# A change to a kernel

A Trainium2 kernel in Tile. Each change is traced through the code before it is run; then its result is given, and at the end why.

## The inputs

From the reference program:

~~~python
D_MODEL = 1024
BATCH = 1
SEQ = 512
DEPTH = 2
WINDOWS = (128, 512, 2048)
DILATIONS = (1, 4, 16)
N_GROUPS = 3
HEADS_PER_GROUP = 8
HEAD_DIM = 128
N_ATTN_HEADS = N_GROUPS * HEADS_PER_GROUP
ATTN_OUT_WIDTH = HEADS_PER_GROUP * HEAD_DIM
QKV_WIDTH = N_GROUPS * 3 * HEADS_PER_GROUP * HEAD_DIM
NUM_BUCKETS = 32
MAX_DISTANCE = 2048
LRU_WIDTH = D_MODEL
LRU_BLOCKS = 4
LRU_BLOCK_WIDTH = LRU_WIDTH // LRU_BLOCKS
LRU_CONV_WIDTH = 4
LRU_C = 8.0
D_FF = 3 * D_MODEL
FFN_CONV_WIDTH = 3
RMS_EPS = 1e-6
NEG_INF = -1e30
N_ATTN_LAYERS = (DEPTH + 1) // 2
N_LRU_LAYERS = DEPTH // 2
kernel_name = "hybrid_dilated_attn_rglru_convffn"
_drawn_inputs = setup_inputs
def setup_inputs(seed: int = 0) -> dict:
    key = jax.random.key(seed)
    ks = jax.random.split(key, 32)
    f32 = jnp.float32
    nrm = lambda k, shape, s: jax.random.normal(k, shape, f32) * s
    gain = lambda k: 1.0 + 0.05 * jax.random.normal(k, (DEPTH, D_MODEL), f32)
    a_target = jax.random.uniform(ks[20], (N_LRU_LAYERS, LRU_WIDTH), f32, 0.9, 0.999)
    p = a_target ** (1.0 / LRU_C)
    lam = jnp.log(p) - jnp.log1p(-p)
    return {
        "x": nrm(ks[0], (BATCH, SEQ, D_MODEL), 1.0),
        "norm_mix_pre": gain(ks[1]),
        "norm_mix_post": gain(ks[2]),
        "norm_ffn_pre": gain(ks[3]),
        "norm_ffn_post": gain(ks[4]),
        "rel_bias": nrm(ks[5], (NUM_BUCKETS, N_ATTN_HEADS), 0.5),
        "attn_w_qkv": nrm(ks[6], (N_ATTN_LAYERS, D_MODEL, QKV_WIDTH), D_MODEL ** -0.5),
        "attn_w_o": nrm(ks[7], (N_ATTN_LAYERS, ATTN_OUT_WIDTH, D_MODEL), ATTN_OUT_WIDTH ** -0.5),
        "lru_w_in": nrm(ks[8], (N_LRU_LAYERS, D_MODEL, 2 * LRU_WIDTH), D_MODEL ** -0.5),
        "lru_conv_w": nrm(ks[9], (N_LRU_LAYERS, LRU_CONV_WIDTH, LRU_WIDTH), LRU_CONV_WIDTH ** -0.5),
        "lru_conv_b": nrm(ks[10], (N_LRU_LAYERS, LRU_WIDTH), 0.02),
        "lru_ga_w": nrm(ks[11], (N_LRU_LAYERS, LRU_BLOCKS, LRU_BLOCK_WIDTH, LRU_BLOCK_WIDTH), LRU_BLOCK_WIDTH ** -0.5),
        "lru_ga_b": nrm(ks[12], (N_LRU_LAYERS, LRU_BLOCKS, LRU_BLOCK_WIDTH), 0.02),
        "lru_gx_w": nrm(ks[13], (N_LRU_LAYERS, LRU_BLOCKS, LRU_BLOCK_WIDTH, LRU_BLOCK_WIDTH), LRU_BLOCK_WIDTH ** -0.5),
        "lru_gx_b": nrm(ks[14], (N_LRU_LAYERS, LRU_BLOCKS, LRU_BLOCK_WIDTH), 0.02),
        "lru_lambda": lam,
        "lru_w_out": nrm(ks[15], (N_LRU_LAYERS, LRU_WIDTH, D_MODEL), LRU_WIDTH ** -0.5),
        "ffn_w_up": nrm(ks[16], (DEPTH, D_MODEL, 2 * D_FF), D_MODEL ** -0.5),
        "ffn_conv_w": nrm(ks[17], (DEPTH, FFN_CONV_WIDTH, 2 * D_FF), FFN_CONV_WIDTH ** -0.5),
        "ffn_conv_b": nrm(ks[18], (DEPTH, 2 * D_FF), 0.02),
        "ffn_w_down": nrm(ks[19], (DEPTH, D_FF, D_MODEL), D_FF ** -0.5),
    }
def setup_inputs(seed=0):
    import zlib
    import numpy as np
    out = dict(_drawn_inputs(seed))
    spreads = {}
    factors = {'lru_ga_b': 28.589, 'lru_gx_b': 8.0}
    for name, (base, spread) in spreads.items():
        noise = np.random.default_rng([zlib.crc32(name.encode()), seed]).standard_normal(out[name].shape)
        drawn = base * np.exp(spread * noise) if base else spread * noise
        out[name] = __import__('jax').numpy.asarray(drawn.astype(out[name].dtype))
    for name, factor in factors.items():
        out[name] = (out[name] * factor).astype(out[name].dtype)
    return out
~~~

## The kernel

This version passes the check below. Parts that the changes do not touch are left out, as marked.

~~~python
import math
from contextlib import ExitStack
import numpy as np
import concourse.bass as bass
import concourse.tile as tile
from concourse import mybir
from concourse.masks import make_identity
from concourse._compat import with_exitstack
F32 = mybir.dt.float32
F32R = mybir.dt.float32r
I32 = mybir.dt.int32
AF = mybir.ActivationFunctionType
ALU = mybir.AluOpType
AX = mybir.AxisListType
P = 128
S = 512
D = 1024
KD = D // P
HEADS = 8
HD = 128
D_FF = 3 * D
EPS = 1e-6
NEG = -1e30
BUCKETS = 32
MAX_DISTANCE = 2048
SCALE = HD**-0.5
TOE = 384
W_UNITS = 8
RAW_BUFS = 3
GEN_BUFS = 28
TOE_BUFS = 2
CP_PAD = 8
WARM = 14
SHORT_ORDER = [
    ([0, 1], [0, 1, 2]), ([0], [3]), ([2, 3], [0]), ([1], [3]), ([2, 3], [1]), ([2], [2, 3]), ([3], [2, 3]),
]
def _bucket(dist):
    max_exact = BUCKETS // 2
    d = np.maximum(dist, 1).astype(np.float64)
    large = max_exact + (
        np.log(d / max_exact) / np.log(MAX_DISTANCE / max_exact) * (BUCKETS - max_exact)
    ).astype(np.int32)
    large = np.minimum(large, BUCKETS - 1)
    return np.where(dist < max_exact, dist, large).astype(np.int32)
# ... lines 45 to 48 left out
    rows = [
        np.where((n0 >= 0) & (n0 <= 128), _bucket(np.clip(n0, 0, 128)), BUCKETS),
        np.where((n1 >= 0) & (n1 <= 127), _bucket(np.clip(n1, 0, 127) * 4), BUCKETS),
        np.where((n1 >= 0) & (n1 <= 127) & (n1 % 4 == 0), _bucket(np.clip(n1, 0, 127) // 4 * 16), BUCKETS),
    ]
# ... lines 54 to 60 left out
    block = (p[:, None] // 32 == np.arange(4)[None, :]).astype(np.float32)
# ... lines 62 to 93 left out
):
    nc = tc.nc
    ctx.enter_context(tc.manual_schedule())
    cp = ctx.enter_context(tc.tile_pool(name="cp", bufs=1))
    twice = cp.tile([P, CP_PAD], F32, tag="pad", name="pad")
    htp = ctx.enter_context(tc.tile_pool(name="htp", bufs=1))
    wp = ctx.enter_context(tc.tile_pool(name="wp", bufs=W_UNITS))
    gp = ctx.enter_context(tc.tile_pool(name="gp", bufs=GEN_BUFS))
    sp = ctx.enter_context(tc.tile_pool(name="sp", bufs=8))
    pp = ctx.enter_context(tc.tile_pool(name="pp", bufs=8, space=bass.MemoryType.PSUM))
    dp = ctx.enter_context(tc.tile_pool(name="dp", bufs=1, space=bass.MemoryType.DRAM))
    uid = [0]
    def nm(s):
        uid[0] += 1
        return f"{s}{uid[0]}"
    def gen(dt=F32, s="g"):
        return gp.tile([P, 512], dt, tag="g", name=nm(s))
    def psum(s="ps"):
        return pp.tile([P, 512], F32, tag="ps", name=nm(s))
    def small(cols, s="s"):
        return sp.tile([P, cols], F32, tag=f"s{cols}", name=nm(s))
    mm = nc.tensor.matmul
    ident = cp.tile([P, P], F32, tag="ident", name="ident")
    make_identity(nc, ident)
    x_sb = cp.tile([P, 4, D], F32, tag="x_sb", name="x_sb")
    def gain(src, layer, eng=nc.gpsimd):
        g = cp.tile([P, D], F32, tag="gain", name=nm("gain"), bufs=2)
        row = src[layer]
        eng.dma_start(g, bass.AP(tensor=row.tensor, offset=row.offset, ap=[[0, P], [1, D]]))
        return g
    def split(hi, lo, raw):
        nc.scalar.activation(hi, raw, AF.Copy)
        nc.vector.tensor_tensor(lo, raw, hi.bitcast(F32), op=ALU.subtract)
    plan = []
    state = {"dma": 0, "cv": 0, "live": 0, "next": 0, "hold": False}
    raws, units, pieces = {}, {}, []
    sides, first_tiles = [], []
    def parts_of(kind, raw):
        if kind == "feat":
            return [raw[:, :, m * P : (m + 1) * P] for m in range(2)]
        if kind == "value":
            return [raw[:, 2 * i : 2 * i + 2, :] for i in range(2)]
        if kind == "rows":
            return [raw[:, i : i + 1, :] for i in range(2)]
        return [raw]
    def pump(limit=2):
        for _ in range(limit):
            i = state["cv"]
            if not pieces and i < state["dma"]:
                pieces.extend((i, j, u) for j, u in enumerate(parts_of(plan[i][0], raws.pop(i))))
                state["cv"] += 1
            if pieces and state["live"] < W_UNITS:
                i, j, raw = pieces.pop(0)
                hi, lo = (
                    wp.tile([P] + list(raw.shape[1:]), F32R, tag=t, name=nm("w" + t)) for t in ("hi", "lo")
                )
                h = raw.shape[1] // 2
                cuts = [(slice(None), slice(0, h)), (slice(None), slice(h, 2 * h))]
                if raw.shape[1] == 1:
                    cuts = [(slice(None), slice(0, 1), slice(n, n + 512)) for n in (0, 512)]
                for c in cuts:
                    split(hi[c], lo[c], raw[c])
                units[i, j] = (hi, lo)
                state["live"] += 1
            while not pieces and state["dma"] < len(plan) and state["dma"] - state["cv"] < RAW_BUFS:
                load()
    def load():
        i = state["dma"]
        kind, kd, cols, srcs = plan[i]
        raw = wp.tile([P, kd, cols], F32, tag="raw", name=nm("raw"), bufs=RAW_BUFS)
        at = 0
        for src, n in srcs:
            if i < 2:
                for k in (0, 2):
                    nc.sync.dma_start(raw[:, k : k + 2, :], src[:, k : k + 2, :])
            else:
                nc.sync.dma_start(raw[:, :, at : at + n] if kind == "value" else raw[:, at : at + n, :], src)
            at += n
        raws[i] = raw
        state["dma"] += 1
    def chunk():
        i = state["next"]
        state["next"] += 1
        return i
    def take(i, j):
        while (i, j) not in units:
            before = state["live"]
            pump(1)
            assert before != state["live"]
        return units[i, j]
    def done(n=1):
        state["live"] -= n
    def side(steps, delay=1):
        sides.append([delay, steps])
    def tick():
        for s in list(sides):
            s[0] -= 1
            if s[0] <= 0:
                try:
                    s[0] = next(s[1])
                except StopIteration:
                    sides.remove(s)
        if not state["hold"]:
            pump(1 if state["live"] >= W_UNITS - 2 else 2)
    def drain():
        while sides:
            tick()
    def w_cols(w, c0):
        plan.append(("feat", KD, 256, [(w[:, c0 : c0 + 256].rearrange("(k p) c -> p k c", p=P), KD)]))
    def w_value(w, *cuts):
        for i in range(2):
            rows = w[i * 512 : (i + 1) * 512, :]
            plan.append(
                ("value", 4, 512, [(rows[:, c0 : c0 + n].rearrange("(k p) c -> p k c", p=P), n) for c0, n in cuts])
            )
    def w_rows(w, r0):
        plan.append(("rows", 2, D, [(w[r0 : r0 + 256, :].rearrange("(k p) c -> p k c", p=P), 2)]))
    PASSES = [(0, 0), (0, 1), (1, 0)]
    def mm3(dst, l, r, start, stop):
        for n, (a, b) in enumerate(PASSES):
            mm(dst, l[a], r[b], start=start and n == 0, stop=stop and n == 2)
    def rms(parts, before=None, after=None):
        ss, b, v, y, q = small(2), small(1), small(1), small(1), small(1)
        for i, h in enumerate(parts):
# ... lines 218 to 231 left out
    def root_table():
        one = small(1)
        nc.scalar.activation(one, ident[:, 0:1], AF.Sqrt)
    def halves(ap):
        return [ap[:, 0:512], ap[:, 512:1024]]
    def new_hT():
        return tuple(htp.tile([P, KD, S], F32R, tag=f"hT{i}", name=nm(f"hT{i}")) for i in range(2))
    def prenorm(t, hT, g, wait):
        xh, gh = halves(x_sb[:, t, :]), halves(g)
        xs = [gen(s="xs") for _ in range(2)]
        def gained(i):
            nc.vector.tensor_tensor(xs[i], xh[i], gh[i], op=ALU.mult)
        y, q = rms(xh, lambda: gained(0), lambda: gained(1))
        for i in range(2):
            nc.vector.tensor_scalar(xs[i], xs[i], y, q, op0=ALU.mult, op1=ALU.mult)
        yield wait
        transposed(t, xs, hT)
    def transposed(t, xs, hT, parts=(0, 1)):
        for i in parts:
            ps = psum("tr")
# ... lines 252 to 256 left out
            nc.scalar.activation(hi, ps3, AF.Copy)
            nc.vector.tensor_tensor(lo, ps3, hi.bitcast(F32), op=ALU.subtract)
    def first_norm(tiles, g):
        n = len(tiles)
        ss, b, v, y, q = (small(2)[:, :n] for _ in range(5))
        s1 = small(2)[:, :n]
        xs = {t: [gen(s="xs") for _ in range(2)] for t in tiles}
        for j, t in enumerate(tiles):
            for i, h in enumerate(halves(x_sb[:, t, :])):
                acc = (ss, s1)[i][:, j : j + 1]
                junk = gen(s="junk")
                if t == 0 and i:
                    nc.vector.tensor_tensor_reduce(
                        junk, h, h, scale=1.0, scalar=0.0, op0=ALU.mult, op1=ALU.add, accum_out=acc
                    )
                else:
                    nc.scalar.activation(junk, h, AF.Square, accum_out=acc)
        nc.vector.tensor_scalar(b, ss, -0.5 / D, -0.5 * EPS, op0=ALU.mult, op1=ALU.add)
        yield xs
        nc.vector.scalar_tensor_tensor(v, s1, -0.5 / D, b, op0=ALU.mult, op1=ALU.add)
        nc.scalar.activation(y, v, AF.Sqrt, scale=-2.0)
        nc.vector.reciprocal(y, y)
        if n == 1:
            nc.vector.scalar_tensor_tensor(q, y, v, y, op0=ALU.mult, op1=ALU.mult)
        else:
            nc.vector.tensor_tensor(q, y, v, op=ALU.mult)
            nc.vector.tensor_tensor(q, q, y, op=ALU.mult)
        nc.vector.scalar_tensor_tensor(y, q, 1.5, y, op0=ALU.add, op1=ALU.mult)
        for j, t in enumerate(tiles):
            for i, h in enumerate(halves(x_sb[:, t, :])):
                nc.vector.scalar_tensor_tensor(
                    xs[t][i], h, y[:, j : j + 1], halves(g)[i], op0=ALU.mult, op1=ALU.mult
                )
        yield xs
    def postnorm(t, banks, g, final):
        xh, gh = halves(x_sb[:, t, :]), halves(g)
        u = [gen(s="post") for _ in range(2)]
        def gained(i):
            nc.vector.tensor_tensor(u[i], banks[i], gh[i], op=ALU.mult)
        y, q = rms(banks, lambda: gained(0), lambda: gained(1))
        nc.vector.tensor_tensor(y, y, q, op=ALU.mult)
        for i in range(2):
            nc.vector.scalar_tensor_tensor(xh[i], u[i], y, xh[i], op0=ALU.mult, op1=ALU.add)
            if final:
                nc.sync.dma_start(out[0, t * P : (t + 1) * P, i * 512 : (i + 1) * 512], xh[i])
    def norms(t, banks, post_g, pre_g, hT):
        state["hold"] = t >= 2
        postnorm(t, banks, post_g, hT is None)
        if hT is not None:
            yield from prenorm(t, hT, pre_g, 3 if t == 3 else 4)
        if t == 3:
            state["hold"] = False
    def feat(W, hT, dst, n0, n1):
        for k in range(KD):
            mm3(
                dst[:, n0:n1],
                [w[:, k, :] for w in W],
                [h[:, k, n0:n1] for h in hT],
                k == 0,
                k == KD - 1,
            )
    def feat_tiles(n, hT, sink, halves=False):
        if halves:
            ids = [chunk() for _ in range(n)]
            W = {}
            banks = [psum() for _ in range(2 * n)]
            for hf in range(2):
                for j in range(2 * n):
                    if not hf:
                        W[j] = take(ids[j // 2], j % 2)
                    feat(W[j], hT, banks[j], hf * 256, hf * 256 + 256)
                    if hf:
                        done()
                        sink(j, banks[j])
                    tick()
            return
        for c in range(n):
            i = chunk()
            for m in range(2):
                ps = psum()
                feat(take(i, m), hT, ps, 0, S)
                done()
                sink(2 * c + m, ps)
                tick()
    def rows_proj(nchunks, act, order, post, pre):
        A = {}
        seq = []
        for _, cs in order:
            seq += [k for c in cs for k in (2 * c, 2 * c + 1) if k not in seq]
        def prep(n):
            for k in seq[:n]:
                if k not in A:
                    A[k] = act(k)
        def run():
            return rows_run(nchunks, A, prep, seq, order, post, pre)
        return prep, run
    def rows_run(nchunks, A, prep, seq, order, post, pre):
        post_g = gain(*post)
        pre_g, hT = (gain(*pre), new_hT()) if pre is not None else (None, None)
        W, banks = {}, {}
        left = {}
        uses = {k: 8 for k in range(2 * nchunks)}
        root_table()
        for tiles, chunks in order:
            for c in chunks:
                if c not in W:
                    i = chunk()
                    W[c] = (i, 0), (i, 1)
                last = len(tiles) == 1
                if last:
                    prep(seq.index(2 * c) + 4)
                    loop = [[(tiles[0], i, kk) for i in range(2) for kk in range(2)]]
                else:
                    loop = [[(t, i, kk) for t in tiles for i in range(2)] for kk in range(2)]
                for n, part in enumerate(loop):
                    prep(seq.index(2 * c + n) + 3)
                    for t, i, kk in part:
                        k = 2 * c + kk
                        if t not in banks:
                            banks[t] = [psum("acc"), psum("acc")]
                            left[t] = [2 * nchunks, 2 * nchunks]
                        mm3(
                            banks[t][i],
                            [a[:, t * P : (t + 1) * P] for a in A[k]],
                            [v[:, 0, i * 512 : (i + 1) * 512] for v in take(*W[c][kk])],
                            left[t][i] == 2 * nchunks,
                            left[t][i] == 1,
                        )
                        left[t][i] -= 1
                        uses[k] -= 1
                        if not uses[k]:
                            done()
                    for t in tiles:
                        if left[t] == [0, 0]:
                            side(norms(t, banks[t], post_g, pre_g, hT))
                    tick()
        return hT
    def act_split(srcs):
        def f(k):
            hi, lo = gen(F32R, "ahi"), gen(F32R, "alo")
            split(hi, lo, srcs[k])
            return hi, lo
        return f
    def columns(parts):
        n = sum(c for _, c in parts)
        st = gen(s="st")
        at = 0
        for src, c in parts:
            nc.gpsimd.dma_start(st[at : at + c, :P], src)
            at += c
        ps = psum("cols")
        nc.tensor.transpose(ps[:, :n], st[:n, :P], ident[:n, :n])
        res = cp.tile([P, n], F32, tag=f"cols{n}", name=nm("cols"), bufs=4 if n == 96 else 1)
        nc.vector.tensor_copy(res, ps[:, :n])
        return res
    ffn_cols, lru_cols = {}, []
    def feature_columns():
# ... lines 414 to 421 left out
        c8 = cp.tile([P, 8], F32, tag="c8", name="c8")
# ... lines 423 to 438 left out
        for layer in range(2):
# ... lines 440 to 443 left out
            yield 1
    def ffn(layer, hT, post, pre):
        ca, cc = ffn_cols[layer]
        def conv(ps, j):
# ... lines 448 to 456 left out
        gv = []
        def sink(b, ps, j):
            m = b % 2
            if b < 2:
                u = conv(ps, 2 * j + m)
                nc.scalar.activation(u, u, AF.Gelu_apprx_tanh)
                gv.append(u)
            else:
                u = conv(ps, 24 + 2 * j + m)
                nc.vector.tensor_tensor(gv[2 * j + m], gv[2 * j + m], u, op=ALU.mult)
        order = [([0, 1, 2, 3], range(9)), ([0], range(9, 12)), ([1], range(9, 12))]
        order += [([2, 3], [9]), ([2], [10, 11]), ([3], [10, 11])]
        prep, run = rows_proj(12, act_split(gv), order, post, pre)
# ... lines 470 to 474 left out
    def attention(hT, post, pre):
        e_sb = gen(s="e")
        back = cp.tile([P, P], F32, tag="back", name="back")
        res2 = cp.tile([P, 8], F32, tag="res", name="res")
        res, block = res2[:, 0:4], res2[:, 4:8]
        rowv = [dp.tile([8, TOE], F32, name=f"rowv{g}") for g in range(3)]
        skew = [dp.tile([8, P, TOE], F32, name=f"skew{g}") for g in range(3)]
        def biases():
            rb = cp.tile([BUCKETS + 1, 24], F32, tag="rb", name="rb")
            nc.gpsimd.memset(rb, NEG)
            nc.gpsimd.dma_start(rb[:BUCKETS, :], rel_bias)
            ohs = [gen(s="oh") for _ in range(3)]
            for g in range(3):
                nc.gpsimd.dma_start(ohs[g][: BUCKETS + 1, :TOE], c_onehot[:, g, :])
            yield 1
            for g in range(3):
                bv = gen(s="bv")
                ps = psum("bv")
                mm(ps[:8, :TOE], rb[:, g * 8 : (g + 1) * 8], ohs[g][: BUCKETS + 1, :TOE], start=True, stop=True)
                nc.vector.tensor_copy(bv[:8, :TOE], ps[:8, :TOE])
                nc.gpsimd.dma_start(rowv[g], bv[:8, :TOE])
                nc.gpsimd.dma_start(
                    skew[g],
                    bass.AP(tensor=rowv[g].tensor, offset=rowv[g].offset, ap=[[TOE, 8], [0, P], [1, TOE]]),
                )
                yield 3
            nc.gpsimd.dma_start(e_sb, c_e.rearrange("p a u -> p (a u)"))
            nc.gpsimd.dma_start(back, c_back)
            nc.gpsimd.dma_start(res2, c_res)
            yield 1
            yield from feature_columns()
        def toeplitz(dst, g, h, n):
            o = skew[g].offset + h * P * TOE + 127
            nc.gpsimd.dma_start(dst, bass.AP(tensor=skew[g].tensor, offset=o, ap=[[TOE - 1, P], [1, n]]))
        vrows = []
        st0 = cp.tile([P, 4, 2, 8], F32, tag="st0", name="st0")
        o0 = []
        def qk(ps, scale, permute):
            o = gen(s="qk")
            dst = o.rearrange("p (r u) -> p r u", r=4) if permute else o
            src = ps.rearrange("p (u r) -> p r u", r=4) if permute else ps
            if scale is not None:
                nc.scalar.activation(dst, src, AF.Copy, scale=scale)
            else:
                nc.vector.tensor_copy(dst, src)
            return o
        def values(vs, permute, midway=None):
            if permute:
                vd = dp.tile([S, 512], F32, name=f"vrows{len(vrows)}")
                vrows.append(vd)
            ids = [chunk(), chunk()]
            banks = {}
            begin = first_tiles[0] if first_tiles else None
            for t in range(4):
                if begin and t < 2:
                    begin(t)
                banks[t] = psum("v")
                for u in range(4):
                    W = take(ids[u // 2], u % 2)
                    steps = [(k, a, b) for k in (2 * u, 2 * u + 1) for a, b in PASSES]
                    if begin and t == 0:
                        steps.sort(key=lambda s: PASSES.index(s[1:]))
                    for k, a, b in steps:
                        mm(
                            banks[t],
                            hT[a][:, k, t * P : (t + 1) * P],
                            W[b][:, k % 2, :],
                            start=(k, a, b) == (0, 0, 0),
                            stop=(k, a, b) == (KD - 1, 1, 0),
                        )
                    if t == 3 and u % 2:
                        done(2)
                if begin and t == 0:
                    continue
                if begin and t == 1:
                    begin(2)
                for u in (0, 1) if begin and t == 1 else (t,):
                    o = gen(s="v")
                    nc.scalar.activation(o, banks[u], AF.Copy)
                    if permute:
                        nc.sync.dma_start(vd[u * P : (u + 1) * P, :], o)
                    else:
                        vs.append(o)
                if t == 3 and permute:
                    by_residue(vd, vs)
                if midway and t == 1:
                    midway()
                tick()
        def by_residue(vd, vs):
            for r in range(4):
                o = gen(s="vp")
                nc.sync.dma_start(o, vd.rearrange("(u r) c -> r u c", r=4)[r])
                vs.append(o)
        def qk_sink(q, k, permute):
            def f(b, ps):
                (q if b % 4 < 2 else k).append(qk(ps, SCALE if b % 4 < 2 else None, permute))
            return f
        def vtile(vs, t, part):
            return vs[t][:, part * P : (part + 1) * P]
        def scores(dst, ps, bias, mx):
            nc.vector.tensor_tensor_reduce(
                dst, ps, bias, scale=1.0, scalar=3 * NEG, op0=ALU.add, op1=ALU.max, accum_out=mx
            )
        def local(h, hh, q, k, v):
            T = gp.tile([P, 256], F32, tag="toe", name=nm("toe"), bufs=TOE_BUFS)
            toeplitz(T, 0, h, 256)
            L = [gen(s="L") for _ in range(2)]
# ... lines 582 to 618 left out
            for a in range(4):
                js = [1] if a == 0 else [0, 1]
                for j in js:
                    mm(po[:, a * P : (a + 1) * P], pts[a, j], vtile(v, a - 1 + j, h % 4), start=j == js[0], stop=j == 1)
            o = gen(s="o0")
            nc.scalar.activation(o, po, AF.Copy)
            o0.append(o)
        def strided(h, hh, qks, v):
            st1 = st1_box[0]
            mx = small(12)
            Ls = []
            for gi, (q, k) in enumerate(qks):
                T = gp.tile([P, 256], F32, tag="toe", name=nm("toe"), bufs=TOE_BUFS)
                toeplitz(T[:, :P], gi + 1, h, P)
                ps = psum("S")
                for r in range(4):
                    c = slice(r * P, (r + 1) * P)
                    mm(ps[:, c], q[hh][:, c], k[hh][:, c], start=True, stop=True)
                L = gen(s="L")
                for r in range(4):
                    c = slice(r * P, (r + 1) * P)
                    scores(L[:, c], ps[:, c], T[:, :P], mx[:, 4 * gi + r : 4 * gi + r + 1])
                Ls.append(L)
            M, nM, c0, den, s12 = small(4), small(4), small(4), small(4), small(8)
            nc.vector.tensor_tensor(M, mx[:, 0:4], mx[:, 4:8], op=ALU.max)
            nc.vector.tensor_tensor(M, M, st1[:, 0, h, :], op=ALU.max)
            nc.vector.tensor_scalar(nM, M, -1.0, None, op0=ALU.mult)
            nc.vector.tensor_tensor(c0, st1[:, 0, h, :], M, op=ALU.subtract)
            nc.scalar.activation(c0, c0, AF.Exp)
            for gi, L in enumerate(Ls):
                for r in range(4):
                    c = slice(r * P, (r + 1) * P)
# ... lines 651 to 683 left out
                res.unsqueeze(1).to_broadcast([P, 4, 4]), op=ALU.mult,
            )
            nc.vector.tensor_reduce(cn, cm.rearrange("p (a r) -> p a r", a=4), axis=AX.X, op=ALU.add)
            o3 = o0[h].rearrange("p (a c) -> p a c", a=4)
            nc.vector.tensor_tensor(o3, o3, cn.unsqueeze(2).to_broadcast([P, 4, P]), op=ALU.mult)
            yield 4
            po = psum("O")
            for r in range(4):
                c = slice(r * P, (r + 1) * P)
                for gi in range(2):
                    mm(po[:, c], vtile(v, r, 2 * gi + hh), pts[gi][:, c], start=gi == 0, stop=gi == 1)
            pt0 = psum("OT")
            for a in range(4):
                c = slice(a * P, (a + 1) * P)
                nc.tensor.transpose(pt0[:, c], o0[h][:, c], ident)
            o = gen(s="oT")
            nc.scalar.activation(o.rearrange("p (u r) -> p r u", r=4), po.rearrange("p (r u) -> p r u", r=4), AF.Copy)
            nc.vector.tensor_tensor(o, o, pt0, op=ALU.add)
            oT[h] = o
        st1_box, oT = [], {}
        def regroup():
            sel = gen(s="sel")
            nc.vector.tensor_tensor(
                sel[:, :256].rearrange("p (m r) -> p m r", r=4),
                st0.rearrange("p a s h -> p (a s h)").unsqueeze(2).to_broadcast([P, 64, 4]),
                res.unsqueeze(1).to_broadcast([P, 64, 4]),
                op=ALU.mult,
            )
            yield 1
            pst = psum("st")
            for a in range(4):
                mm(pst[:, :64], e_sb[:, a * P : (a + 1) * P], sel[:, a * 64 : (a + 1) * 64], start=a == 0, stop=a == 3)
            st1 = cp.tile([P, 2, 8, 4], F32, tag="st1", name="st1")
            nc.vector.tensor_copy(st1.rearrange("p s h r -> p (s h r)"), pst[:, :64])
            st1_box.append(st1)
        build = biases()
        next(build)
        for hp in range(4):
            q, k = [], []
            if hp % 2 == 0:
                v = []
                values(v, False)
            if hp == 0:
                first_tiles.clear()
                side(build)
            feat_tiles(2, hT, qk_sink(q, k, False))
            for hh in range(2):
                side(local(2 * hp + hh, hh, q, k, v), 1 + hh)
        side(regroup(), 4)
        prep, run = rows_proj(4, act_split(oT), SHORT_ORDER, post, pre)
        for hp in range(4):
            qs, ks, v = [], [], []
            feat_tiles(4, hT, qk_sink(qs, ks, True))
            both = [(qs[2 * g : 2 * g + 2], ks[2 * g : 2 * g + 2]) for g in range(2)]
            for hh in range(2):
                side(strided(2 * hp + hh, hh, both, v), 1 + hh)
            last = hp == 3
            values(v, True, (lambda: prep(2)) if last else None)
            if last:
                prep(4)
        return run()
    def lru(hT, post, pre):
        cl, c8 = lru_cols
        xb, xs = [], []
        def conv(ps, j):
            u = gen(s="xb")
            nc.scalar.activation(u, ps, AF.Identity, scale=cl[:, 24 + j : 25 + j], bias=cl[:, 32 + j : 33 + j])
            for d in (1, 2, 3):
# ... lines 752 to 760 left out
        def gates(n):
            W = take(chunk(), 0)
# ... lines 763 to 803 left out
        def gate(j):
            if j < len(hs) and j < len(gb):
                nc.vector.tensor_tensor(hs[j], hs[j], gb[j], op=ALU.mult)
        def gate_out(j2):
            def f(m, ps):
                u = gen(s="gb")
                nc.scalar.activation(u, ps, AF.Gelu_apprx_tanh)
                gb.append(u)
                gate(len(gb) - 1)
            feat_tiles(1, hT, f)
# ... lines 814 to 822 left out
        prep, run = rows_proj(4, act_split(hs), SHORT_ORDER, post, pre)
        prep(4)
        decay((2, 3))
        gate_out(2)
        gate_out(3)
        return run()
    qkv, w_in = attn_w_qkv[0], lru_w_in[0]
    for hp in range(4):
        if hp % 2 == 0:
            w_value(qkv, (2 * D + hp * 256, 512))
        for j in range(2):
            w_cols(qkv, j * D + hp * 256)
    for hp in range(4):
        for g, j in ((1, 0), (1, 1), (2, 0), (2, 1)):
            w_cols(qkv, g * 3 * D + j * D + hp * 256)
        w_value(qkv, *((g * 3 * D + 2 * D + hp * 256, 256) for g in (1, 2)))
    for c in range(4):
        w_rows(attn_w_o[0], c * 256)
    for layer in range(2):
        if layer:
            lru_parts = [("x", 0), ("x", 1), ("x", 2), ("g", 0), ("x", 3), ("g", 1), ("g", 2), ("g", 3)]
            for kind, n in lru_parts + [("b", n) for n in range(4)]:
                if kind == "g":
                    plan.append(("gate", 4, 256, [(w[0, n].rearrange("(k p) c -> p k c", p=P), 2) for w in (lru_ga_w, lru_gx_w)]))
# ... lines 847 to 855 left out
    def warm_up():
        one, ps = gen(F32R, "one"), psum("warm")
        nc.vector.memset(one.bitcast(F32), 1.0)
        for _ in range(WARM):
            mm(ps, one[:, :P], one, start=True, stop=True)
    hT = new_hT()
    warm_up()
    root_table()
    for i in range(2):
        c = slice(i * 512, (i + 1) * 512)
        nc.sync.dma_start(x_sb[:, 0, c], x[0, 0:P, c])
    g = gain(norm_mix_pre, 0, nc.sync)
    load()
    for t in range(1, 4):
        nc.sync.dma_start(x_sb[:, t, :], x[0, t * P : (t + 1) * P, :])
        if t == 1:
            load()
    norm_of = {t: first_norm(tiles, g) for t, tiles in ((0, [0]), (1, [1]), (2, [2, 3]))}
    def start(t):
        if t == 0:
            next(norm_of[0])
            xs = next(norm_of[0])
            pump(1)
# ... lines 879 to 892 left out
    hT = attention(hT, (norm_mix_post, 0), (norm_ffn_pre, 0))
    hT = ffn(0, hT, (norm_ffn_post, 0), (norm_mix_pre, 1))
    hT = lru(hT, (norm_mix_post, 1), (norm_ffn_pre, 1))
    ffn(1, hT, (norm_ffn_post, 1), None)
    drain()
_INS = [
# ... lines 899 to 902 left out
def kernel(**inputs):
# ... lines 904 to 911 left out
    for name, value in [(n, inputs[n]) for n in _INS] + list(consts.items()):
        a = _np.ascontiguousarray(value)
        arrays[f"in_{name}_dram"] = a
        args.append(nc.dram_tensor(f"in_{name}_dram", a.shape, _mybir.dt.from_np(a.dtype), kind="ExternalInput").ap())
    args.append(nc.dram_tensor("out_0_dram", (1, S, D), _mybir.dt.float32, kind="ExternalOutput").ap())
# ... lines 917 to 921 left out
~~~

## The check

Each version is built for the chip and then run in the instruction-level simulator with its race detector on. The run must end, and the outputs must be finite and agree with the reference within bounds. A version can fail by a data race, a semaphore race, a deadlock, NaN or inf, wrong values, a read of memory that it has not written, or a refusal by the build. The simulator fills memory that was never written with NaN and refuses most reads of bytes that still belong to an earlier tile. Tile gives a tile its slot at its first write; tiles of one tag take their slots in the order in which the code first writes them, while other ready work may be reordered; a deadlock over slots is found when the kernel is built.

## Change 1, to the kernel above

~~~diff
--- before.py
+++ after.py
@@ -34,6 +34,10 @@
 SHORT_ORDER = [
     ([0, 1], [0, 1, 2]), ([0], [3]), ([2, 3], [0]), ([1], [3]), ([2, 3], [1]), ([2], [2, 3]), ([3], [2, 3]),
 ]
+LAST_ORDER = [
+    ([0, 1], [0, 1, 2]), ([2], [0]), ([0], [3]), ([1], [3]), ([3], [0]), ([2, 3], [1]), ([2], [2, 3]), ([3], [2, 3]),
+]
+VALUE_STEPS = [(0, 1), (0, 2), (0, 3), (1, 0), (1, 1), (1, 2)]
 def _bucket(dist):
     max_exact = BUCKETS // 2
     d = np.maximum(dist, 1).astype(np.float64)
@@ -115,12 +119,20 @@
     mm = nc.tensor.matmul
     ident = cp.tile([P, P], F32, tag="ident", name="ident")
     make_identity(nc, ident)
-    x_sb = cp.tile([P, 4, D], F32, tag="x_sb", name="x_sb")
-    def gain(src, layer, eng=nc.gpsimd):
-        g = cp.tile([P, D], F32, tag="gain", name=nm("gain"), bufs=2)
-        row = src[layer]
-        eng.dma_start(g, bass.AP(tensor=row.tensor, offset=row.offset, ap=[[0, P], [1, D]]))
-        return g
+    xs_sb = []
+    def load_x(t, cuts=1):
+        xt = cp.tile([P, D], F32, tag="x", name=nm("x"), bufs=4)
+        n = D // cuts
+        for i in range(cuts):
+            c = slice(i * n, (i + 1) * n)
+            nc.sync.dma_start(xt[:, c], x[0, t * P : (t + 1) * P, c])
+        return xt
+    def gains(*srcs, eng=nc.gpsimd):
+        g = cp.tile([P, 2, D], F32, tag="gain", name=nm("gain"))
+        for i, (src, layer) in enumerate(srcs):
+            row = src[layer]
+            eng.dma_start(g[:, i, :], bass.AP(tensor=row.tensor, offset=row.offset, ap=[[0, P], [1, D]]))
+        return [g[:, i, :] for i in range(2)]
     def split(hi, lo, raw):
         nc.scalar.activation(hi, raw, AF.Copy)
         nc.vector.tensor_tensor(lo, raw, hi.bitcast(F32), op=ALU.subtract)
@@ -128,22 +140,28 @@
     state = {"dma": 0, "cv": 0, "live": 0, "next": 0, "hold": False}
     raws, units, pieces = {}, {}, []
     sides, first_tiles = [], []
+    total = {}
     def parts_of(kind, raw):
         if kind == "feat":
             return [raw[:, :, m * P : (m + 1) * P] for m in range(2)]
-        if kind == "value":
+        if kind == "held":
+            total["held"] = raw
+            return []
+        if kind in ("value", "sum0", "sum"):
             return [raw[:, 2 * i : 2 * i + 2, :] for i in range(2)]
         if kind == "rows":
             return [raw[:, i : i + 1, :] for i in range(2)]
         return [raw]
     def pump(limit=2):
         for _ in range(limit):
-            i = state["cv"]
-            if not pieces and i < state["dma"]:
+            while not pieces and state["cv"] < state["dma"]:
+                i = state["cv"]
                 pieces.extend((i, j, u) for j, u in enumerate(parts_of(plan[i][0], raws.pop(i))))
                 state["cv"] += 1
             if pieces and state["live"] < W_UNITS:
                 i, j, raw = pieces.pop(0)
+                if plan[i][0] in ("sum0", "sum"):
+                    raw = added(plan[i][0], j, raw)
                 hi, lo = (
                     wp.tile([P] + list(raw.shape[1:]), F32R, tag=t, name=nm("w" + t)) for t in ("hi", "lo")
                 )
@@ -157,6 +175,15 @@
                 state["live"] += 1
             while not pieces and state["dma"] < len(plan) and state["dma"] - state["cv"] < RAW_BUFS:
                 load()
+    def added(kind, j, raw):
+        if kind == "sum0" and j == 0:
+            total["sum"] = cp.tile([P, 4, 512], F32, tag="gain", name=nm("sum"))
+        h = slice(2 * j, 2 * j + 2)
+        part = total["sum"][:, h, :]
+        for n in range(2):
+            old = total["held"][:, h, :] if kind == "sum0" else part
+            nc.vector.tensor_tensor(part[:, n, :], old[:, n, :], raw[:, n, :], op=ALU.add)
+        return part
     def load():
         i = state["dma"]
         kind, kd, cols, srcs = plan[i]
@@ -167,7 +194,7 @@
                 for k in (0, 2):
                     nc.sync.dma_start(raw[:, k : k + 2, :], src[:, k : k + 2, :])
             else:
-                nc.sync.dma_start(raw[:, :, at : at + n] if kind == "value" else raw[:, at : at + n, :], src)
+                nc.sync.dma_start(raw[:, :, at : at + n] if kd == 4 and cols == 512 else raw[:, at : at + n, :], src)
             at += n
         raws[i] = raw
         state["dma"] += 1
@@ -206,6 +233,11 @@
             plan.append(
                 ("value", 4, 512, [(rows[:, c0 : c0 + n].rearrange("(k p) c -> p k c", p=P), n) for c0, n in cuts])
             )
+    def w_quarter(kind, w, i, cuts):
+        rows = w[i * 512 : (i + 1) * 512, :]
+        plan.append(
+            (kind, 4, 512, [(rows[:, c0 : c0 + n].rearrange("(k p) c -> p k c", p=P), n) for c0, n in cuts])
+        )
     def w_rows(w, r0):
         plan.append(("rows", 2, D, [(w[r0 : r0 + 256, :].rearrange("(k p) c -> p k c", p=P), 2)]))
     PASSES = [(0, 0), (0, 1), (1, 0)]
@@ -237,7 +269,7 @@
     def new_hT():
         return tuple(htp.tile([P, KD, S], F32R, tag=f"hT{i}", name=nm(f"hT{i}")) for i in range(2))
     def prenorm(t, hT, g, wait):
-        xh, gh = halves(x_sb[:, t, :]), halves(g)
+        xh, gh = halves(xs_sb[t]), halves(g)
         xs = [gen(s="xs") for _ in range(2)]
         def gained(i):
             nc.vector.tensor_tensor(xs[i], xh[i], gh[i], op=ALU.mult)
@@ -262,7 +294,7 @@
         s1 = small(2)[:, :n]
         xs = {t: [gen(s="xs") for _ in range(2)] for t in tiles}
         for j, t in enumerate(tiles):
-            for i, h in enumerate(halves(x_sb[:, t, :])):
+            for i, h in enumerate(halves(xs_sb[t])):
                 acc = (ss, s1)[i][:, j : j + 1]
                 junk = gen(s="junk")
                 if t == 0 and i:
@@ -283,13 +315,13 @@
             nc.vector.tensor_tensor(q, q, y, op=ALU.mult)
         nc.vector.scalar_tensor_tensor(y, q, 1.5, y, op0=ALU.add, op1=ALU.mult)
         for j, t in enumerate(tiles):
-            for i, h in enumerate(halves(x_sb[:, t, :])):
+            for i, h in enumerate(halves(xs_sb[t])):
                 nc.vector.scalar_tensor_tensor(
                     xs[t][i], h, y[:, j : j + 1], halves(g)[i], op0=ALU.mult, op1=ALU.mult
                 )
         yield xs
     def postnorm(t, banks, g, final):
-        xh, gh = halves(x_sb[:, t, :]), halves(g)
+        xh, gh = halves(xs_sb[t]), halves(g)
         u = [gen(s="post") for _ in range(2)]
         def gained(i):
             nc.vector.tensor_tensor(u[i], banks[i], gh[i], op=ALU.mult)
@@ -345,14 +377,15 @@
             seq += [k for c in cs for k in (2 * c, 2 * c + 1) if k not in seq]
         def prep(n):
             for k in seq[:n]:
-                if k not in A:
-                    A[k] = act(k)
+                a = None if k in A else act(k)
+                if a:
+                    A[k] = a
         def run():
             return rows_run(nchunks, A, prep, seq, order, post, pre)
         return prep, run
     def rows_run(nchunks, A, prep, seq, order, post, pre):
-        post_g = gain(*post)
-        pre_g, hT = (gain(*pre), new_hT()) if pre is not None else (None, None)
+        post_g, pre_g = gains(*[g for g in (post, pre) if g is not None])
+        hT = new_hT() if pre is not None else None
         W, banks = {}, {}
         left = {}
         uses = {k: 8 for k in range(2 * nchunks)}
@@ -393,6 +426,8 @@
         return hT
     def act_split(srcs):
         def f(k):
+            if isinstance(srcs, dict) and k not in srcs:
+                return None
             hi, lo = gen(F32R, "ahi"), gen(F32R, "alo")
             split(hi, lo, srcs[k])
             return hi, lo
@@ -518,10 +553,7 @@
             else:
                 nc.vector.tensor_copy(dst, src)
             return o
-        def values(vs, permute, midway=None):
-            if permute:
-                vd = dp.tile([S, 512], F32, name=f"vrows{len(vrows)}")
-                vrows.append(vd)
+        def values(vs):
             ids = [chunk(), chunk()]
             banks = {}
             begin = first_tiles[0] if first_tiles else None
@@ -551,15 +583,114 @@
                 for u in (0, 1) if begin and t == 1 else (t,):
                     o = gen(s="v")
                     nc.scalar.activation(o, banks[u], AF.Copy)
-                    if permute:
-                        nc.sync.dma_start(vd[u * P : (u + 1) * P, :], o)
-                    else:
-                        vs.append(o)
-                if t == 3 and permute:
-                    by_residue(vd, vs)
-                if midway and t == 1:
-                    midway()
+                    vs.append(o)
                 tick()
+        def sums(n):
+            def cut(i, j, h):
+                return hT[h][:, 4 * i : 4 * i + 4, j * 256 : (j + 1) * 256]
+            made = {}
+            run = [gen(s="run") for _ in range(2)]
+            terms_of = {
+                3: [((1, 1), 1), ((0, 1), -1)],
+                2: [((0, 0), 1)],
+                4: [((1, 0), -1)],
+                1: [((0, 1), 1), ((0, 0), -1)],
+            }
+            def make(*names):
+                for name in names:
+                    terms = terms_of[name]
+                    T = tuple(cp.tile([P, 4, 256], F32R, tag="x", name=nm("T"), bufs=4) for _ in range(2))
+                    made[name] = T
+                    for m in range(2):
+                        r = run[m].rearrange("p (k c) -> p k c", k=2)
+                        h = slice(2 * m, 2 * m + 2)
+                        parts = [(cut(*ij, x)[:, h, :].bitcast(F32), sg) for ij, sg in terms for x in range(2)]
+                        if name in (3, 1):
+                            (a, _), (b, _) = parts[:2]
+                            nc.vector.tensor_tensor(r, a, b, op=ALU.add)
+                            parts = parts[2:]
+                        for a, sg in parts:
+                            nc.vector.tensor_tensor(r, r, a, op=ALU.add if sg > 0 else ALU.subtract)
+                        split(T[0][:, h, :], T[1][:, h, :], r)
+                        yield 1
+            return made, make
+        def product(banks, act):
+            i = chunk()
+            for j in range(2):
+                W = take(i, j)
+                for u in range(2):
+                    for k in range(2):
+                        for n, (a, b) in enumerate(PASSES):
+                            mm(
+                                banks[u],
+                                act(a)[:, 2 * j + k, u * P : (u + 1) * P],
+                                W[b][:, k, :],
+                                start=(j, k, n) == (0, 0, 0),
+                                stop=(j, k, n) == (1, 1, 2),
+                            )
+                done()
+        def value_steps(p0):
+            vds = [dp.tile([S, 512], F32, name=f"vrows{p0 + i}") for i in range(2)]
+            vrows.extend(vds)
+            T, make = sums(p0)
+            def block(i, j):
+                return lambda a: hT[a][:, 4 * i : 4 * i + 4, j * 256 : (j + 1) * 256]
+            def total_of(name):
+                return lambda a: T[name][a]
+            def two():
+                return [psum("vq") for _ in range(2)]
+            def out(p, s, tiles):
+                for u in range(2):
+                    t = 2 * s + u
+                    nc.sync.dma_start(vds[p][t * P : (t + 1) * P, :], tiles[u])
+            def each(dst, a, b, op):
+                for u in range(2):
+                    nc.vector.tensor_tensor(dst[u], a[u], b[u], op=op)
+            def steps():
+                q = two()
+                c = [gen(s="c") for _ in range(2)]
+                product(q, block(0, 0))
+                for u in range(2):
+                    nc.scalar.activation(c[u], q[u], AF.Copy)
+                q = two()
+                product(q, block(1, 0))
+                o = [gen(s="v") for _ in range(2)]
+                each(o, c, q, ALU.add)
+                out(0, 0, o)
+                side(make(3, 2))
+                yield
+                chunk()
+                q = two()
+                y = [gen(s="y") for _ in range(2)]
+                product(q, total_of(3))
+                each(y, c, q, ALU.add)
+                side(make(4))
+                yield
+                q = two()
+                product(q, total_of(2))
+                each(y, q, y, ALU.subtract)
+                each(c, q, c, ALU.subtract)
+                side(make(1))
+                yield
+                q = two()
+                product(q, block(1, 1))
+                each(c, q, c, ALU.subtract)
+                yield
+                q = two()
+                product(q, total_of(4))
+                o = [gen(s="v") for _ in range(2)]
+                each(o, y, q, ALU.subtract)
+                out(1, 0, o)
+                yield
+                chunk()
+                q = two()
+                product(q, total_of(1))
+                each(y, y, q, ALU.add)
+                each(c, c, q, ALU.subtract)
+                out(1, 1, y)
+                out(0, 1, c)
+                yield
+            return steps()
         def by_residue(vd, vs):
             for r in range(4):
                 o = gen(s="vp")
@@ -622,11 +753,15 @@
                     mm(po[:, a * P : (a + 1) * P], pts[a, j], vtile(v, a - 1 + j, h % 4), start=j == js[0], stop=j == 1)
             o = gen(s="o0")
             nc.scalar.activation(o, po, AF.Copy)
-            o0.append(o)
-        def strided(h, hh, qks, v):
+            od = dp.tile([P, 512], F32, name=f"o0d{h}")
+            nc.sync.dma_start(od, o)
+            o0.append(od)
+        def strided(h, hh, qks, v, ahead=None):
             st1 = st1_box[0]
             mx = small(12)
             Ls = []
+            ow = gen(s="ow")
+            nc.sync.dma_start(ow, o0[h])
             for gi, (q, k) in enumerate(qks):
                 T = gp.tile([P, 256], F32, tag="toe", name=nm("toe"), bufs=TOE_BUFS)
                 toeplitz(T[:, :P], gi + 1, h, P)
@@ -639,6 +774,8 @@
                     c = slice(r * P, (r + 1) * P)
                     scores(L[:, c], ps[:, c], T[:, :P], mx[:, 4 * gi + r : 4 * gi + r + 1])
                 Ls.append(L)
+                if ahead and not gi:
+                    yield 1
             M, nM, c0, den, s12 = small(4), small(4), small(4), small(4), small(8)
             nc.vector.tensor_tensor(M, mx[:, 0:4], mx[:, 4:8], op=ALU.max)
             nc.vector.tensor_tensor(M, M, st1[:, 0, h, :], op=ALU.max)
@@ -684,9 +821,9 @@
                 res.unsqueeze(1).to_broadcast([P, 4, 4]), op=ALU.mult,
             )
             nc.vector.tensor_reduce(cn, cm.rearrange("p (a r) -> p a r", a=4), axis=AX.X, op=ALU.add)
-            o3 = o0[h].rearrange("p (a c) -> p a c", a=4)
+            o3 = ow.rearrange("p (a c) -> p a c", a=4)
             nc.vector.tensor_tensor(o3, o3, cn.unsqueeze(2).to_broadcast([P, 4, P]), op=ALU.mult)
-            yield 4
+            yield 2 if ahead else 4
             po = psum("O")
             for r in range(4):
                 c = slice(r * P, (r + 1) * P)
@@ -695,7 +832,7 @@
             pt0 = psum("OT")
             for a in range(4):
                 c = slice(a * P, (a + 1) * P)
-                nc.tensor.transpose(pt0[:, c], o0[h][:, c], ident)
+                nc.tensor.transpose(pt0[:, c], ow[:, c], ident)
             o = gen(s="oT")
             nc.scalar.activation(o.rearrange("p (u r) -> p r u", r=4), po.rearrange("p (r u) -> p r u", r=4), AF.Copy)
             nc.vector.tensor_tensor(o, o, pt0, op=ALU.add)
@@ -718,29 +855,57 @@
             st1_box.append(st1)
         build = biases()
         next(build)
+        def step(n):
+            next(steps)
+            tick()
         for hp in range(4):
             q, k = [], []
             if hp % 2 == 0:
                 v = []
-                values(v, False)
+                values(v)
             if hp == 0:
                 first_tiles.clear()
                 side(build)
-            feat_tiles(2, hT, qk_sink(q, k, False))
+            if hp == 1:
+                steps = value_steps(0)
+            sink = qk_sink(q, k, False)
+            for j in range(2):
+                feat_tiles(1, hT, lambda m, ps: sink(2 * j + m, ps))
+                if hp:
+                    step(j)
             for hh in range(2):
                 side(local(2 * hp + hh, hh, q, k, v), 1 + hh)
         side(regroup(), 4)
-        prep, run = rows_proj(4, act_split(oT), SHORT_ORDER, post, pre)
+        prep, run = rows_proj(4, act_split(oT), LAST_ORDER, post, pre)
+        steps = value_steps(2)
         for hp in range(4):
             qs, ks, v = [], [], []
-            feat_tiles(4, hT, qk_sink(qs, ks, True))
-            both = [(qs[2 * g : 2 * g + 2], ks[2 * g : 2 * g + 2]) for g in range(2)]
-            for hh in range(2):
-                side(strided(2 * hp + hh, hh, both, v), 1 + hh)
             last = hp == 3
-            values(v, True, (lambda: prep(2)) if last else None)
+            sink = qk_sink(qs, ks, True)
+            heads = []
+            for j in range(4):
+                if j == 3:
+                    by_residue(vrows[hp], v)
+                if j == 2 and last:
+                    both = [(qs[:2], ks[:2])]
+                    heads = [strided(6 + hh, hh, both, v, True) for hh in range(2)]
+                    for g in heads:
+                        next(g)
+                feat_tiles(1, hT, lambda m, ps: sink(2 * j + m, ps))
+                if (hp, j) in VALUE_STEPS:
+                    step(j)
             if last:
+                both.append((qs[2:], ks[2:]))
                 prep(4)
+                for hh, g in enumerate(heads):
+                    next(g)
+                    side(g, 3 + hh)
+                for t in range(4):
+                    xs_sb[t] = load_x(t)
+            else:
+                both = [(qs[2 * g : 2 * g + 2], ks[2 * g : 2 * g + 2]) for g in range(2)]
+                for hh in range(2):
+                    side(strided(2 * hp + hh, hh, both, v), 1 + hh)
         return run()
     def lru(hT, post, pre):
         cl, c8 = lru_cols
@@ -827,15 +992,34 @@
         gate_out(3)
         return run()
     qkv, w_in = attn_w_qkv[0], lru_w_in[0]
+    def quarters(p0):
+        def q(kind, i, f):
+            return kind, qkv, i, [(g * 3 * D + 2 * D + (p0 + f) * 256, 256) for g in (1, 2)]
+        return [
+            [q("value", 0, 0), q("value", 1, 0)],
+            [q("held", 0, 0), q("sum0", 0, 1)],
+            [q("sum", 1, 1)],
+            [q("sum", 1, 0)],
+            [q("value", 1, 1)],
+            [q("held", 0, 1), q("sum0", 1, 1)],
+        ]
     for hp in range(4):
+        if hp == 1:
+            parts = iter(quarters(0))
         if hp % 2 == 0:
             w_value(qkv, (2 * D + hp * 256, 512))
         for j in range(2):
             w_cols(qkv, j * D + hp * 256)
+            if hp:
+                for q in next(parts):
+                    w_quarter(*q)
+    parts = iter(quarters(2))
     for hp in range(4):
-        for g, j in ((1, 0), (1, 1), (2, 0), (2, 1)):
+        for c, (g, j) in enumerate(((1, 0), (1, 1), (2, 0), (2, 1))):
             w_cols(qkv, g * 3 * D + j * D + hp * 256)
-        w_value(qkv, *((g * 3 * D + 2 * D + hp * 256, 256) for g in (1, 2)))
+            if (hp, c) in VALUE_STEPS:
+                for q in next(parts):
+                    w_quarter(*q)
     for c in range(4):
         w_rows(attn_w_o[0], c * 256)
     for layer in range(2):
@@ -861,13 +1045,11 @@
     hT = new_hT()
     warm_up()
     root_table()
-    for i in range(2):
-        c = slice(i * 512, (i + 1) * 512)
-        nc.sync.dma_start(x_sb[:, 0, c], x[0, 0:P, c])
-    g = gain(norm_mix_pre, 0, nc.sync)
+    xs_sb.append(load_x(0, 2))
+    g = gains((norm_mix_pre, 0), eng=nc.sync)[0]
     load()
     for t in range(1, 4):
-        nc.sync.dma_start(x_sb[:, t, :], x[0, t * P : (t + 1) * P, :])
+        xs_sb.append(load_x(t))
         if t == 1:
             load()
     norm_of = {t: first_norm(tiles, g) for t, tiles in ((0, [0]), (1, [1]), (2, [2, 3]))}
~~~

### Trace

1. Hunks in order.
   - `LAST_ORDER` and `VALUE_STEPS` are added.
   - `x_sb` becomes four `[P, D]` tiles, tag "x", bufs=4. `gain` becomes `gains`, one `[P, 2, D]` tile, tag "gain", one buffer.
   - `parts_of`, `pump`, `added` and `load` gain the kinds "held", "sum0" and "sum". The sum tile is `[P, 4, 512]`, tag "gain".
   - `w_quarter` is added, and the norms read `xs_sb[t]`.
   - `prep` and `act_split` tolerate a missing `oT[k]`; `rows_run` calls `gains` once.
   - `values(vs)` loses its permute form. `sums`, `product` and `value_steps` compute V for two head pairs with seven block products.
   - `o0` goes to DRAM tiles and `strided` reads it back into `ow`. `strided` gains an early yield (`ahead`).
   - The head-pair loops and the weight plan interleave the new steps; x is reloaded at the end of attention.

2. Is the seven-product algebra right? Let A[s][k] be token half s, contraction half k, and B[k][f] the weights. `cut(i, j, h)` is A[j][i].
   - X3 = A11−A10, X2 = X3+A00, X4 = X2−A01, X1 = A10−A00.
   - Plan sums in order: B00+B01; then +B11; then +B10; later B01+B11 afresh.
   - Step 0: c = A00B00, o = c + A01B10 = C00, written by `out(0, 0, o)`.
   - Step 1: y = c + X3(B00+B01).
   - Step 2: q = X2(B00+B01+B11); y = q−y = (A11−A10)B11 + A00(B01+B11); c = q − A00B00.
   - Step 3: c = A11·(all four) − c.
   - Step 4: y − X4B11 = A00B01 + A01B11 = C01, `out(1, 0, o)`.
   - Step 5: y + X1(B01+B11) = A10B01 + A11B11 = C11; c − the same product = A10B00 + A11B10 = C10.

   All four blocks are right, and `out`'s p and s match. The extra fp32 additions lose little.

3. Does chunk order equal plan order? First set, hp=1: plan is cols, value(0,0), value(1,0), cols, held, sum0. Code is `feat_tiles(1…)`, two `product`s, `feat_tiles`, `chunk()` for held, `product`. hp=2: value pair, cols, sum(1,1), cols, sum(1,0) against `values`, feat, step, feat, step. hp=3: cols, value(1,1), cols, held, sum0 against steps 4 and 5. The second set uses `VALUE_STEPS` on both sides. They agree. `product` calls `done()` once per piece, so its used pieces do not stay live.

4. A held raw is popped but still read later: can a load steal its slot in a circle? `load()` in `pump` runs only when `not pieces`, up to three ahead of `cv`. When held index i is popped, dma = i+3, so `while not pieces and state["cv"] < state["dma"]` pops i+1 at once. Raw i+3, which reuses slot i, is loaded only after both pieces of sum0 have been traced through `added`. The read of held comes before the reuse.

5. "gain" slot: first `g`, then the sum tiles, then each `rows_run`. Shapes are 2·1024·4 = 8192 and 4·512·4 = 8192 bytes. sum0 is plan index 9, behind value and column units, so with eight live units it is reached after `start` has finished the first norm. Each later sum0 follows the conversion of all earlier sum pieces, and the attention `gains` follows step 5. For `ffn(1)` only half 0 is written; half 1 is returned as `pre_g` but `hT is None` keeps `prenorm` from reading it. Closed.

6. "x" slots, 4096 bytes each, as are `[P, 4, 256]` F32R tiles. X3 takes two, X2 two, X4 reuses X3's, X1 reuses X2's. `side(make(4))` is registered after `product(q, total_of(3))`, and `side(make(1))` after `total_of(2)`. Is each T written before use? The tick in `step` makes 3/m=0; two feature ticks make 3/m=1 and 2/m=0; then step 1 reads X3, complete. The next tick runs 2/m=1 first, then 4/m=0, since `sides` keeps order; `run[0]` holds X2 by then. 4/m=1 follows one tick later, and `make(1)` is registered only after a further step. Closed. `load_x(t)` later rereads the unchanged input x before `postnorm`, and T use has ended.

7. Operand legality. `each` has one PSUM and one SBUF input, within the limit of one PSUM tensor input for VectorE that the Trainium skill's PSUM page gives. `make` reads F32 views in SBUF, and `split` writes F32R. Each `product` bank is its own PSUM tile with `start` on its first matmul, so no two groups share a bank. DMAs touch only SBUF and DRAM.

8. V rows: `by_residue(vrows[hp], v)` runs at j==3. Pairs 0 and 1 were finished in the local phase; pairs 2 and 3 finish at (1,2), before hp=2. The DRAM tiles carry tracked dependencies. `o0` entries are appended in head order, and each `ow` loads its own head's tile.

9. Early heads: `both = [(qs[:2], ks[:2])]` is iterated by a generator, and `both.append(...)` precedes the second `next(g)`, so a list iterator sees group 2. `v` is the same list, filled at j==3.
   - Is `oT[6]` and `oT[7]` ready for chunk 3? `LAST_ORDER` gives 6 ticks for ([0,1],[0,1,2]) and one for ([2],[0]): seven before `A[6]`.
   - With delays 3 and 4, one hidden yield, and `yield 2`, the heads end at ticks 5 and 6. More hidden yields would make `A[k]` a missing key. Lines 651–683 are left out, so this rests on them; the slack of a tick or two looks sized to fit.

10. `LAST_ORDER` coverage: every tile meets chunks 0, 1, 2, 3, so `uses[k]` goes 8 to 0 and `left` reaches zero. Six units are live before chunk 3, eight with it, equal to W_UNITS. PSUM: tiles 0, 1, 2 hold six banks; heads 6 and 7 take their O and OT banks by tick 6. Tile 0's banks are read at tick 8, before tile 3 asks for two.

11. "g" slots, 28. Near `prep(4)` at hp=3: second-group q and k 4, v 4, L 2, `ow` 2, `oT[4]` and `oT[5]` 2, A 8: about 22. The second L's make 24; later tiles are offset as q and k are released. In the value-step overlap c, y and run add 6, while the eight resident `o0` tiles are gone. With a new qk tile, old qk 8, v 4 and one head's L and `ow`, the first tick of hp=1 totals about 22. Hidden transients prevent an exact count, but no circular wait shows.

12. Space: x 16 KiB and gain 8 KiB are the same totals as before. `small(4)` has 8 slots; the two early heads each need M, nM, c0 and den in their second segment, and M dies after c0. Tile's release order follows the trace there, with no visible shortfall.

13. Forecast: no certain fault appears. The riskiest new access is the held raw, closed by the `while not pieces` pop together with the load gate. What remains open is the hidden yield count of `strided` and the peak of "g" slots; either would surface at the build. A pass is the likelier outcome.

Verdict before the run: it passes the check (chance of passing: 75 in 100).

### Result

The version passed the check. It also gave the right result on a Trainium2 chip.

## Why change 1 passed

A near version deadlocked:

~~~text
DeadlockException: Deadlock detected!
Tile toe362_1925 (needed by I-1926, InstDMACopy from kernel.py::543) is waiting for a slot of tag 'toe' of pool 'gp' (bufs=2); all of that tag's slots are held by toe299_1590, toe312_1652.
Tile T241_1222 (needed by I-1227, InstActivation from kernel.py::137) is waiting for a slot of tag 'x' of pool 'cp' (bufs=4); all of that tag's slots are held by T180_937, T181_938, T206_1076, T207_1077.
If the tiles on a line above must be live at the same time, raise bufs= for their tag or give some of them another tag.
  line 1096, in kernel: with _tile.TileContext(nc) as tc:
~~~

From that version to this one (the hunks that bear on the fault; 2 others are left out):

~~~diff
--- before.py
+++ after.py
@@ -591,12 +591,13 @@
             made = {}
             run = [gen(s="run") for _ in range(2)]
-            steps = [
-                (3, [((1, 1), 1), ((0, 1), -1)]),
-                (2, [((0, 0), 1)]),
-                (4, [((1, 0), -1)]),
-                (1, [((0, 1), 1), ((0, 0), -1)]),
-            ]
-            def make():
-                for name, terms in steps:
+            terms_of = {
+                3: [((1, 1), 1), ((0, 1), -1)],
+                2: [((0, 0), 1)],
+                4: [((1, 0), -1)],
+                1: [((0, 1), 1), ((0, 0), -1)],
+            }
+            def make(*names):
+                for name in names:
+                    terms = terms_of[name]
                     T = tuple(cp.tile([P, 4, 256], F32R, tag="x", name=nm("T"), bufs=4) for _ in range(2))
                     made[name] = T
@@ -613,6 +614,6 @@
                         split(T[0][:, h, :], T[1][:, h, :], r)
                         yield 1
-            return made, make()
-        def product(banks, act, start, stop):
+            return made, make
+        def product(banks, act):
             i = chunk()
             for j in range(2):
@@ -649,31 +650,33 @@
                 q = two()
                 c = [gen(s="c") for _ in range(2)]
-                product(q, block(0, 0), True, True)
+                product(q, block(0, 0))
                 for u in range(2):
                     nc.scalar.activation(c[u], q[u], AF.Copy)
-                product(q, block(1, 0), False, True)
+                q = two()
+                product(q, block(1, 0))
                 o = [gen(s="v") for _ in range(2)]
-                for u in range(2):
-                    nc.scalar.activation(o[u], q[u], AF.Copy)
+                each(o, c, q, ALU.add)
                 out(0, 0, o)
-                side(make)
+                side(make(3, 2))
                 yield
                 chunk()
                 q = two()
                 y = [gen(s="y") for _ in range(2)]
-                product(q, total_of(3), True, True)
+                product(q, total_of(3))
                 each(y, c, q, ALU.add)
+                side(make(4))
                 yield
                 q = two()
-                product(q, total_of(2), True, True)
+                product(q, total_of(2))
                 each(y, q, y, ALU.subtract)
+                each(c, q, c, ALU.subtract)
+                side(make(1))
+                yield
+                q = two()
+                product(q, block(1, 1))
                 each(c, q, c, ALU.subtract)
                 yield
                 q = two()
-                product(q, block(1, 1), True, True)
-                each(c, q, c, ALU.subtract)
-                yield
-                q = two()
-                product(q, total_of(4), True, True)
+                product(q, total_of(4))
                 o = [gen(s="v") for _ in range(2)]
                 each(o, y, q, ALU.subtract)
~~~

The tightest place is the "x" tag. It has `bufs=4`, each operand sum takes two tiles, and each `value_steps` set makes four sums in the order 3, 2, 4, 1. Sum 4 must take the slots of sum 3, and sum 1 those of sum 2, so each pair must have been read first.

Here `side(make(4))` follows `product(q, total_of(3))`, and `side(make(1))` follows `product(q, total_of(2))`. No reusing write is traced before the product that frees its slots. The order 3, 2, 4, 1 also keeps the value that sum 4 subtracts from in `run`.

The near version registered one generator, `side(make)`, which ran through all four sums, a half per tick. After step 1 of the first set, its tick finishes sum 2. The four ticks in `values(v)` at `hp == 2` then make both halves of 4 and of 1, before step 2 reads sum 2.

The message says `T241_1222`, needed by an activation, waits for tag 'x', held by `T180_937`, `T181_938`, `T206_1076` and `T207_1077`. Likely `T241_1222` is sum 1 and the holders are sums 2 and 4; the message does not name them. The 'toe' line is likely a consequence. The rule (slots taken at first write, in code order per tag) comes from the statement of the check.

The trace in hindsight. The forecast was right. Step 6 decided it: it follows the four "x" slots, the half-sums per tick and the two `side` calls placed after the products that free the slots, which is the point the near version breaks. Step 13 ranks the held raw as riskiest, while the near run points to "x". Step 5 leans on the mostly left-out `start`, step 9 on an assumed single hidden yield in `strided`, and step 11 on a partial "g" count. The pass settles that neither the `A[k]` lookup nor the "g" peak fails in this version.

To carry over. When a helper generator under `tc.manual_schedule()` fills tiles of a tag with fewer slots than tiles, check that each reusing write is registered after the last read of the tile it replaces, counting every tick in between, including those of other routines such as `values`.
